# A change to a kernel

A Trainium2 kernel in Tile for eight cores. Each change is traced through the code before it is run; then its result is given, and at the end why.

## The inputs

From the reference program:

~~~python
D_MODEL = 1024
BATCH = 1
SEQ = 1024
DEPTH = 2
CTX_LEN = 256
GRID_W = 64
GMLP_HEADS = 4
GMLP_HEAD_DIM = 64
GMLP_CHUNK = 128
W_A = GMLP_HEADS * GMLP_HEAD_DIM
DIFF_HEADS = 4
DIFF_HEAD_DIM = 64
DIFF_V_DIM = 2 * DIFF_HEAD_DIM
W_B = DIFF_HEADS * DIFF_V_DIM
CONV_GROUPS = 4
CONV_GROUP_DIM = 64
CONV_WIDTH = 3
W_C = CONV_GROUPS * CONV_GROUP_DIM
D_MIX = W_A + W_B + W_C
D_IN = 3 * W_A + 4 * W_B + 4 * W_C
KV_START = 3 * W_A + W_B
KV_END = KV_START + 2 * W_B
Q_BLOCK = 128
ROPE_BASE = 10000.0
ROPE_PAIRS = DIFF_HEAD_DIM // 4
EPS = 1e-6
kernel_name = "hybrid_parallel_heads_dit_trunk"
_drawn_inputs = setup_float32
def setup_float32(seed: int = 0) -> dict:
    key = jax.random.key(0)
    ks = jax.random.split(key, 24)
    f32 = jnp.float32
    nrm = lambda k, shape, s: jax.random.normal(k, shape, f32) * s
    return {
        "x": nrm(ks[0], (BATCH, SEQ, D_MODEL), 1.0),
        "c": nrm(ks[1], (BATCH, D_MODEL), 1.0),
        "ctx": nrm(ks[2], (BATCH, CTX_LEN, D_MODEL), 1.0),
        "c_ctx": nrm(ks[3], (D_MODEL,), 1.0),
        "w_mod": nrm(ks[4], (DEPTH, D_MODEL, 3 * D_MODEL), 0.5 * D_MODEL ** -0.5),
        "b_mod": nrm(ks[5], (DEPTH, 3 * D_MODEL), 0.02),
        "norm_g": 1.0 + nrm(ks[6], (DEPTH, D_MODEL), 0.02),
        "w_in": nrm(ks[7], (DEPTH, D_MODEL, D_IN), D_MODEL ** -0.5),
        "w_out": nrm(ks[8], (DEPTH, D_MIX, D_MODEL), D_MIX ** -0.5),
        "sgu_norm_g": 1.0 + nrm(ks[9], (DEPTH, W_A), 0.02),
        "sgu_w": nrm(ks[10], (DEPTH, GMLP_HEADS, GMLP_CHUNK, GMLP_CHUNK), GMLP_CHUNK ** -0.5),
        "sgu_b": 1.0 + nrm(ks[11], (DEPTH, GMLP_HEADS, GMLP_CHUNK), 0.02),
        "lambda_q1": nrm(ks[12], (DEPTH, DIFF_HEAD_DIM), 0.1),
        "lambda_k1": nrm(ks[13], (DEPTH, DIFF_HEAD_DIM), 0.1),
        "lambda_q2": nrm(ks[14], (DEPTH, DIFF_HEAD_DIM), 0.1),
        "lambda_k2": nrm(ks[15], (DEPTH, DIFF_HEAD_DIM), 0.1),
        "subln_g": 1.0 + nrm(ks[16], (DEPTH, DIFF_V_DIM), 0.02),
        "conv_w": nrm(ks[17], (DEPTH, CONV_WIDTH, W_C), CONV_WIDTH ** -0.5),
        "conv_b": nrm(ks[18], (DEPTH, W_C), 0.02),
        "final_g": 1.0 + nrm(ks[19], (D_MODEL,), 0.02),
    }
def setup_float32(seed=0):
    import zlib
    import numpy as np
    out = dict(_drawn_inputs(seed))
    spreads = {}
    factors = {'ctx': 2.97,
     'norm_g': 6.203,
     'sgu_norm_g': 64.0,
     'sgu_b': 64.0,
     'lambda_q1': 7.455,
     'lambda_k1': 5.764,
     'lambda_q2': 6.372,
     'lambda_k2': 8.0,
     'subln_g': 64.0,
     'conv_b': 63.278,
     'final_g': 8.046}
    for name, (base, spread) in spreads.items():
        noise = np.random.default_rng([zlib.crc32(name.encode()), seed]).standard_normal(out[name].shape)
        drawn = base * np.exp(spread * noise) if base else spread * noise
        out[name] = __import__('jax').numpy.asarray(drawn.astype(out[name].dtype))
    for name, factor in factors.items():
        out[name] = (out[name] * factor).astype(out[name].dtype)
    return out
def setup_inputs():
    return {k: jnp.asarray(v).astype(jnp.bfloat16) for k, v in setup_float32(0).items()}
~~~

## The kernel

This version passes the check below. Parts that the changes do not touch are left out, as marked.

~~~python
import math
import numpy as np
import concourse.bass as bass
import concourse.tile as tile
from concourse import mybir
F32 = mybir.dt.float32
BF16 = mybir.dt.bfloat16
ACTF = mybir.ActivationFunctionType
ALU = mybir.AluOpType
AX = mybir.AxisListType
P = 128
NC = 8
D = 1024
KT = 8
TL = 128
TC = 32
T = TL + TC
DEPTH = 2
EPS = 1e-6
WINDOW = 4
WBUFS = 8
ALL8 = ("core_a", "core_b", "hbm")
GROUPS = [list(range(NC))]
COL_Q, COL_K, COL_V = 768, 1280, 1792
COL_U, COL_AV, COL_AZ = 0, 256, 512
COL_BZ, COL_CB, COL_CC, COL_CX, COL_CZ = 2304, 2816, 3072, 3328, 3584
KV_K, KV_V, KV_VC, KV_N = 0, 640, 1152, 1280
def input_shard_spec():
    return {
        "x": (None, ALL8, None),
        "ctx": (None, ALL8, None),
        "w_mod": (None, None, ALL8),
        "b_mod": (None, ALL8),
    }
def _rope_table():
    inv = 10000.0 ** (-np.arange(16, dtype=np.float32) / 16.0)
    tab = np.zeros((NC, P, 2, TL), np.float32)
    tok = np.arange(NC * TL)
    row, col = (tok // 64).astype(np.float32), (tok % 64).astype(np.float32)
    for d in range(P):
        dd = d % 64
        axis, half, pair = dd // 32, (dd % 32) // 16, dd % 16
        ang = ((row if axis == 0 else col) * inv[pair]).astype(np.float32)
        tab[:, d, 0, :] = np.cos(ang).reshape(NC, TL)
        tab[:, d, 1, :] = (np.sin(ang) * (-1.0 if half == 0 else 1.0)).reshape(NC, TL)
    return tab
SHUF = [(i + 16) % 32 for i in range(32)]
def kernel(tc, ins, outs):
    with (
        tc.sbuf_pool(name="const", bufs=1) as cp,
        tc.sbuf_pool(name="wts", bufs=1) as wp,
        tc.sbuf_pool(name="work", bufs=1) as sp,
        tc.psum_pool(name="psS", bufs=2) as psS,
        tc.psum_pool(name="psW", bufs=2) as psW,
        tc.manual_schedule(),
    ):
        _body(tc, ins, outs, cp, wp, sp, psS, psW)
def _sel_table():
    sel = np.zeros((DEPTH * 4, DEPTH, 2, P), np.float32)
    for l in range(DEPTH):
        for ct in range(2):
            for hh in range(2):
                sel[l * 4 + 2 * ct + hh, l, ct, hh * 64 : hh * 64 + 64] = 1.0
    return sel.reshape(DEPTH * 4, DEPTH * 2 * P)
def _body(tc, ins, outs, cp, wp, sp, psS, psW):
# ... lines 66 to 70 left out
    sel_d = nc.inline_tensor(_sel_table(), name="sel_tab")
    halo_d = [nc.dram_tensor(f"halo_d{l}", [NC + 2, 4, 256], F32) for l in range(DEPTH)]
    vnc_d = nc.dram_tensor("vnc_d", [NC * TC, 256], BF16)
    def wbank(dt=F32):
        return psW.tile([P, 512 if dt == F32 else 1024], dt, name="wb", tag="w")
    def stile(name, dt=F32):
        return psS.tile([P, 1536 if dt == F32 else 3072], dt, name=name, tag="S")
    def rsqrt16(eng, y, x):
        shp = list(x.shape)
        n = int(np.prod(shp[1:]))
        t = sp.tile([P, n], F32, name="nwt", tag="nwt%d" % n, bufs=2)
        t = t[0 : shp[0], :]
        eng.tensor_scalar(y.bitcast(I32), x.bitcast(I32), -0.5, float(0x5F3759DF), ALU.mult, ALU.add)
        for c in (3.0, 12.0):
            if n == 1:
                eng.tensor_scalar(t, y, x, y, ALU.mult, ALU.mult)
                eng.tensor_scalar(y, t, -c, y, ALU.add, ALU.mult)
            else:
                eng.tensor_tensor(t, y, y, ALU.mult)
                eng.tensor_tensor(t, t, x, ALU.mult)
                eng.scalar_tensor_tensor(y, t, -c, y, ALU.add, ALU.mult)
    stream = []
    def wdma(dst, src):
        i = sync.dma_start(out=dst, in_=src)
        if len(stream) >= WINDOW:
            tc.add_manual_dep(
                i.ins, stream[-WINDOW].ins.name,
                mybir.DependencyInfo(mybir.DependencyClass.Sync, mybir.DependencyReason.DATA),
                reason="weight stream window",
            )
        stream.append(i)
    wt = {}
    def load_w(l, name, c0, n=512, into=None, off=0):
        if name == "cz":
            t = wp.tile([P, KT, 256], BF16, name=f"w_{name}{l}", tag="wcz")
        elif into is None:
            t = wp.tile([P, KT, 512], BF16, name=f"w_{name}{l}", tag="wbig", bufs=WBUFS)
        else:
            t = into
        nh = 2 if n == 512 else 1
        for a in range(nh):
            ks = slice(a * KT // nh, (a + 1) * KT // nh)
            wdma(t[:, ks, off : off + n], ins["w_in"][l, a * D // nh : (a + 1) * D // nh, c0 : c0 + n].rearrange("(k p) c -> p k c", p=P))
        wt[(l, name)] = t[:, :, off : off + n]
        return t
    def load_wmod(l):
        t = wp.tile([P, KT, 384], BF16, name=f"wmod{l}", tag="wmod")
        for a in range(2):
            wdma(t[:, 4 * a : 4 * a + 4, :], ins["w_mod"][l, a * 512 : a * 512 + 512, :].rearrange("(k p) c -> p k c", p=P))
        return t
    def load_wout(l):
        t = wp.tile([P, KT, D], BF16, name=f"wout{l}", tag="wout")
        for a in range(4):
            wdma(t[:, 2 * a : 2 * a + 2, :], ins["w_out"][l, a * 256 : a * 256 + 256, :].rearrange("(k p) c -> p k c", p=P))
        wt[(l, "out")] = t
    cvec = cp.tile([16, P], BF16, name="cvec")
    sync.dma_start(out=cvec[0:8, :], in_=ins["c"][:, :].rearrange("o (k p) -> (o k) p", p=P))
    sync.dma_start(out=cvec[8:16, :], in_=ins["c_ctx"][:].rearrange("(k p) -> k p", p=P))
    wmod = [load_wmod(0), None]
    xin = sp.tile([P, D], BF16, name="xin")
    act.dma_start(out=xin[:], in_=ins["x"][0])
    cin = sp.tile([TC, D], BF16, name="cin")
    act.dma_start(out=cin[:], in_=ins["ctx"][0])
    vec1 = cp.tile([22, P], BF16, name="vec1")
    act.dma_start(out=vec1[0:16, :], in_=ins["norm_g"][:, :].rearrange("l (k p) -> (l k) p", p=P))
    act.dma_start(out=vec1[16:22, :], in_=ins["b_mod"][:, :].rearrange("l (j p) -> (l j) p", p=P))
    ident = cp.tile([P, P], BF16, name="ident")
    identf = cp.tile([P, P], F32, name="identf")
    ones = cp.tile([P, P], BF16, name="ones")
    onesf = cp.tile([P, P], F32, name="onesf")
    epst = cp.tile([P, 1], F32, name="epst")
    junk = cp.tile([P, 1], F32, name="junk")
    zt = cp.tile([4, 256], F32, name="zt")
    lrhs = cp.tile([P, 2, DEPTH], F32, name="lrhs")
    pool.memset(identf[:], 0.0)
    pool.affine_select(
        out=identf[:], in_=identf[:], compare_op=ALU.not_equal, fill=1.0, base=0,
        pattern=[[-1, P]], channel_multiplier=1,
    )
    dve.memset(ones[:], 1.0)
    dve.memset(onesf[:], 1.0)
    dve.memset(epst[:], EPS)
    dve.memset(zt[:], 0.0)
    dve.memset(lrhs[:], 0.0)
    dve.tensor_copy(ident[:], identf[:])
    vec2 = cp.tile([34, P], BF16, name="vec2")
    pool.dma_start(out=vec2[8:20, :], in_=ins["conv_w"][:, :, :].rearrange("l w (c p) -> (l w c) p", p=P))
    pool.dma_start(out=vec2[20:24, :], in_=ins["conv_b"][:, :].rearrange("l (c p) -> (l c) p", p=P))
    pool.dma_start(out=vec2[24:28, :], in_=ins["sgu_norm_g"][:, :].rearrange("l (c p) -> (l c) p", p=P))
    pool.dma_start(out=vec2[28:30, :], in_=ins["subln_g"][:, :])
    for i, n in enumerate(["lambda_q1", "lambda_k1", "lambda_q2", "lambda_k2"]):
# ... lines 162 to 165 left out
    cs = cp.tile([P, 16], F32, name="cs")
    dve.tensor_copy(cs[:], pv[:, 0:16])
    ce = cp.tile([P, 16], F32, name="ce")
    act.activation(ce[:], cs[:], ACTF.Exp, scale=-1.0)
    dve.tensor_scalar(ce[:], ce[:], 1.0, None, ALU.add)
    dve.reciprocal(ce[:], ce[:])
    silc = cp.tile([P, 2, KT], BF16, name="silc")
    dve.tensor_tensor(silc[:].rearrange("p a k -> p (a k)"), ce[:], cs[:], ALU.mult)
    V1 = cp.tile([P, 22], F32, name="V1")
    V2 = cp.tile([P, 34], F32, name="V2")
    modrow = [cp.tile([6, P], F32, name=f"modrow{l}") for l in range(DEPTH)]
    modall = [cp.tile([48, P], F32, name=f"modall{l}") for l in range(DEPTH)]
    modT = [cp.tile([P, 24, 2], F32, name=f"modT{l}") for l in range(DEPTH)]
    amul = [cp.tile([P, KT, 2], F32, name=f"amul{l}") for l in range(DEPTH)]
    def mod_rows(l):
        pm = wbank()
        for j in range(3):
            for k in range(KT):
                pe.matmul(
                    pm[:, 2 * j : 2 * j + 2], wmod[l][:, k, j * P : (j + 1) * P], silc[:, :, k],
                    start=(k == 0), stop=(k == KT - 1),
                )
        mc = cp.tile([P, 3, 2], F32, name=f"mc{l}")
        dve.tensor_tensor(
            mc[:], pm[:, 0:6].rearrange("p (j c) -> p j c", c=2),
            V1[:, 16 + 3 * l : 19 + 3 * l].unsqueeze(2).to_broadcast([P, 3, 2]), ALU.add,
        )
        pr = wbank()
        pe.transpose(pr[0:6, 0:P], mc[:].rearrange("p j c -> p (j c)"), identf[:])
        dve.tensor_copy(modrow[l][:], pr[0:6, 0:P])
    def mod_finish(l):
        pm = wbank()
        pe.transpose(pm[:, 0:48], modall[l][:], identf[0:48, 0:48])
        dve.tensor_copy(modT[l][:].rearrange("p t c -> p (t c)"), pm[:, 0:48])
        dve.scalar_tensor_tensor(
            amul[l][:], modT[l][:, 8:16, :], 1.0, V1[:, l * 8 : l * 8 + 8].unsqueeze(2).to_broadcast([P, KT, 2]),
            ALU.add, ALU.mult,
        )
    xT = sp.tile([P, KT, T], F32, name="xT")
    pxa = stile("pxa", BF16)
    for k in range(KT):
        pe.transpose(pxa[:, k * TL : (k + 1) * TL], xin[:, k * P : (k + 1) * P], ident[:])
    for k in range(KT):
        pe.transpose(pxa[:, 1024 + k * TC : 1024 + (k + 1) * TC], cin[:, k * P : (k + 1) * P], ident[0:TC, 0:TC])
    pv1 = wbank(BF16)
    pe.transpose(pv1[:, 0:22], vec1[:], ident[0:22, 0:22])
    dve.tensor_copy(V1[:], pv1[:, 0:22])
    dve.tensor_copy(xT[:, :, 0:TL], pxa[:, 0:1024].rearrange("p (k t) -> p k t", t=TL))
    dve.tensor_copy(xT[:, :, TL:T], pxa[:, 1024:1280].rearrange("p (k t) -> p k t", t=TC))
    mod_rows(0)
    with tc.collective(replica_groups=GROUPS, shared_outs=[modall[0][:]], sems=1) as cc:
        cc.remote_dma_broadcast_einops(modall[0][:], modrow[0][:], remote_sem=cc.sems[0], repeat="R c f -> S (R c) f")
        cc.wait_inc(cc.sems[0], 16, acquire=[modall[0][:]])
    sq = sp.tile([P, KT, T], BF16, name="sq")
    sd = sp.tile([P, T], F32, name="sd")
    rstd = sp.tile([P, T], F32, name="rstd")
    xr = sp.tile([P, KT, T], F32, name="xr")
    def ssq_to_rstd(n):
        pss = wbank()
        for k in range(KT):
            pe.matmul(pss[:, 0:n], ones[:], sq[:, k, 0:n], start=(k == 0), stop=(k == KT - 1))
        act.activation(sd[:, 0:n], pss[:, 0:n], ACTF.Sqrt, bias=epst[:], scale=1.0 / D)
        dve.reciprocal(rstd[:, 0:n], sd[:, 0:n])
    act.activation(sq[:], xT[:], ACTF.Square)
    ssq_to_rstd(T)
    for k in range(KT):
        dve.tensor_tensor(xr[:, k, :], xT[:, k, :], rstd[:], ALU.mult)
    load_w(0, "k", COL_K)
    load_w(0, "v", COL_V)
    ropet = cp.tile([P, 2, TL], F32, name="ropet")
    pid_s = sync.partition_id()
    wdma(ropet[:], rope_d[bass.ds(pid_s, 1)].rearrange("o p a t -> (o p) a t"))
    load_w(0, "q", COL_Q)
    load_w(0, "ccx", COL_CC)
    load_w(0, "uv", COL_U)
    t_ = load_w(0, "az", COL_AZ, 256)
    load_w(0, "cb", COL_CB, 256, into=t_, off=256)
    load_w(0, "cz", COL_CZ, 256)
    load_w(0, "bz", COL_BZ)
    wmod[1] = load_wmod(1)
    wsr = cp.tile([P, DEPTH * 4, P], BF16, name="wsr")
    wdma(wsr[:], ins["sgu_w"][:, :, :, :].rearrange("l h p q -> p (l h) q"))
    wsc = cp.tile([TC, 4, P], BF16, name="wsc")
    poff = (pid_s % 4) * TC
    wdma(wsc[:], ins["sgu_w"][0, :, bass.ds(poff, TC), :].rearrange("h p q -> p h q"))
    sgub = cp.tile([8, P], BF16, name="sgub")
    sgubc = cp.tile([4, TC], BF16, name="sgubc")
    sel = cp.tile([8, DEPTH * 2 * P], F32, name="sel")
    selb = cp.tile([8, DEPTH * 2 * P], BF16, name="selb")
    wdma(sgub[:], ins["sgu_b"][:, :, :].rearrange("l h p -> (l h) p"))
    wdma(sgubc[:], ins["sgu_b"][0, :, bass.ds(poff, TC)])
    wdma(sel[:], sel_d[:, :])
    for l in range(DEPTH):
        wdma(halo_d[l][0], zt[:])
        wdma(halo_d[l][NC + 1], zt[:])
    load_wout(0)
    lam_init = [0.8 - 0.6 * math.exp(-0.3 * l) for l in range(DEPTH)]
    hcw = cp.tile([P, 16], F32, name="hcw")
    sub = cp.tile([P, DEPTH], F32, name="sub")
    nlam = cp.tile([P, DEPTH], F32, name="nlam")
    def setup_vectors():
        pv2 = wbank(BF16)
        pe.transpose(pv2[:, 0:34], vec2[:], ident[0:34, 0:34])
        dve.tensor_copy(V2[:], pv2[:, 0:34])
        dve.tensor_scalar(hcw[:], V2[:, 8:24], 0.5, None, ALU.mult)
# ... lines 271 to 282 left out
        lex = cp.tile([P, 2 * DEPTH], F32, name="lex")
# ... lines 284 to 287 left out
    wsT = cp.tile([P, DEPTH * 4, P], BF16, name="wsT")
    wscT = cp.tile([P, 4, TC], BF16, name="wscT")
    bsb = cp.tile([P, DEPTH * 2, P], BF16, name="bsb")
    bsc = cp.tile([P, 2, TC], BF16, name="bsc")
    def setup_sgu():
# ... lines 293 to 305 left out
        for ct in range(2):
            pe.matmul(pc_[:, ct * TC : (ct + 1) * TC], selb[0:4, ct * P : (ct + 1) * P], sgubc[:], start=True, stop=True)
        dve.tensor_copy(bsc[:].rearrange("p i q -> p (i q)"), pc_[:, 0 : 2 * TC])
    for l in range(DEPTH):
        upd = l < DEPTH - 1
        TT = T if upd else TL
        h = sp.tile([P, KT, T], BF16, name="h")
        if l > 0:
            ssq_to_rstd(T)
        else:
            mod_finish(0)
        for k in range(KT):
            if l > 0:
                dve.tensor_tensor(xr[:, k, :], xT[:, k, :], rstd[:], ALU.mult)
            if k % 2 == 0:
                dve.tensor_scalar(
                    h[:, k, 0:TL], xr[:, k, 0:TL], amul[l][:, k, 0:1], modT[l][:, k, 0:1], ALU.mult, ALU.add
                )
            else:
                act.activation(
                    h[:, k, 0:TL], xr[:, k, 0:TL], ACTF.Identity, bias=modT[l][:, k, 0:1], scale=amul[l][:, k, 0:1]
                )
            pool.tensor_scalar(
                h[:, k, TL:T], xr[:, k, TL:T], amul[l][:, k, 1:2], modT[l][:, k, 1:2], ALU.mult, ALU.add
            )
        def proj(dst, w, ntok=T, tok0=0):
            for c in range(w.shape[2] // P):
                for k in range(KT):
                    pe.matmul(
                        dst(c), w[:, k, c * P : (c + 1) * P], h[:, k, tok0 : tok0 + ntok],
                        start=(k == 0), stop=(k == KT - 1),
                    )
        def pair(ps, n):
            return lambda c: ps[:, (c // 2) * 512 + (c % 2) * T : (c // 2) * 512 + (c % 2) * T + n]
        def v3(ps, o):
            return ps[:, o : o + 2 * T].rearrange("p (c t) -> p c t", t=T)
        kvs = sp.tile([P, KV_N], BF16, name="kvs")
        qT = sp.tile([P, 4, T], BF16, name="qT")
        def rope(ps, dst, scale):
            ksh = sp.tile([P, 2, TL], F32, name="ksh", bufs=2)
            dve.stream_shuffle(ksh[:], ps[:, :, 0:TL], SHUF)
            t1 = sp.tile([P, 2, TL], F32, name="t1", bufs=2)
            dve.scalar_tensor_tensor(
                t1[:], ps[:, :, 0:TL], scale, ropet[:, 0:1, :].to_broadcast([P, 2, TL]), ALU.mult, ALU.mult
            )
            t2 = sp.tile([P, 2, TL], F32, name="t2", bufs=2)
            dve.scalar_tensor_tensor(
                t2[:], ksh[:], scale, ropet[:, 1:2, :].to_broadcast([P, 2, TL]), ALU.mult, ALU.mult
            )
            pool.tensor_tensor(dst[:, :, 0:TL], t1[:], t2[:], ALU.add)
        kvl = sp.tile([P, NC, KV_N], BF16, name=f"kvg{l}", tag="kvg")
        ks = kvs[:, KV_K : KV_K + 4 * T].rearrange("p (h t) -> p h t", t=T)
        pk = stile("pk")
        proj(pair(pk, T), wt[(l, "k")])
        for b in range(2):
            ps = v3(pk, b * 512)
            act.copy(ks[:, 2 * b : 2 * b + 2, TL:T], ps[:, :, TL:T])
            rope(ps, ks[:, 2 * b : 2 * b + 2, :], 1.0)
        pvv = stile("pvv")
        for k in range(KT):
            pe.matmul(pvv[:, 0:512], h[:, k, 0:TL], wt[(l, "v")][:, k, :], start=(k == 0), stop=(k == KT - 1))
        proj(lambda c: pvv[:, 512 + c * TC : 512 + (c + 1) * TC], wt[(l, "v")], TC, TL)
        act.copy(kvs[:, KV_V : KV_V + 512], pvv[:, 0:512])
        act.copy(kvs[:, KV_VC : KV_VC + 128], pvv[:, 512:640])
        shared = [kvl[:], halo_d[l][1 : NC + 1]]
        if upd:
            shared += [vnc_d[:, :], modall[l + 1][:]]
        with tc.collective(replica_groups=GROUPS, shared_outs=shared, sems=4 if upd else 2) as cc:
            cc.remote_dma_broadcast_einops(kvl[:], kvs[:], remote_sem=cc.sems[0], repeat="R p f -> S p R f")
            pq = stile("pq")
            proj(pair(pq, TT), wt[(l, "q")], TT)
            for b in range(2):
                ps = v3(pq, b * 512)
                if upd:
                    act.mul(qT[:, 2 * b : 2 * b + 2, TL:T], ps[:, :, TL:T], 0.125)
                rope(ps, qT[:, 2 * b : 2 * b + 2, :], 0.125)
            tb = sp.tile([P, 2, 164], F32, name="tb")
            pc = stile("pc")
            proj(pair(pc, TT), wt[(l, "ccx")], TT)
            ccs = sp.tile([P, 2, T], F32, name="ccs")
            pcc, pcx = v3(pc, 0), v3(pc, 512)
            act.copy(ccs[:, :, 0:TT], pcc[:, :, 0:TT])
            dve.tensor_tensor(tb[:, :, 1 : 1 + TL], pcx[:, :, 0:TL], ccs[:, :, 0:TL], ALU.mult)
            ed = sp.tile([P, 2, 4], F32, name="ed")
# ... lines 390 to 404 left out
            edr = sp.tile([4, 256], F32, name="edr")
            dve.tensor_copy(edr[:], pe_[0:4, 0:256])
            proj(lambda c: pu[:, 1024 + c * T : 1024 + c * T + TT], wt[(l, "uv")][:, :, 0:256], TT)
            vn = sp.tile([P, 256], BF16, name="vn")
            gss = sp.tile([P, 2], F32, name="gss")
            gsq = sp.tile([P, 256], BF16, name="gsq")
            vnc = sp.tile([TC, 256], BF16, name="vnc")
            def vnorm(src, np_, dst, col):
                gv = sp.tile([P, 256], F32, name="gv", bufs=2)
                act.activation(gv[0:np_, :], src, ACTF.Gelu_apprx_tanh)
                act.activation(gsq[0:np_, :], gv[0:np_, :], ACTF.Square, accum_out=gss[0:np_, col : col + 1])
                rs_ = sp.tile([P, 2], F32, name="rs_", bufs=2)
                dve.tensor_scalar(rs_[0:np_, 0:1], gss[0:np_, col : col + 1], 1.0 / 256, EPS, ALU.mult, ALU.add)
                rsqrt16(dve, rs_[0:np_, 1:2], rs_[0:np_, 0:1])
                dve.tensor_scalar(dst, gv[0:np_, :], rs_[0:np_, 1:2], 1.0 / 16, ALU.mult, ALU.mult)
# ... lines 420 to 422 left out
            gu = sp.tile([P, 2, T], F32, name="gu")
# ... lines 424 to 436 left out
            def gate(ps, g2, n):
                th = sp.tile([P, 2, T], F32, name="th", tag="th", bufs=2)
                act.activation(th[:, :, 0:TT], ps[:, :, 0:TT], ACTF.Tanh, scale=0.5)
                dve.scalar_tensor_tensor(g2, th[:, :, 0:TT], 1.0, ps[:, :, 0:TT], ALU.add, ALU.mult)
            uz = sp.tile([P, 2, T], F32, name="uz")
            gate(v3(pz, 0), uz[:, :, 0:TT], 2)
            dve.tensor_tensor(uz[:, :, 0:TT], uz[:, :, 0:TT], gu[:, :, 0:TT], ALU.mult)
            cbz = sp.tile([P, 2, T], F32, name="cbz")
# ... lines 445 to 451 left out
            g2b = sp.tile([P, 4, T], F32, name="g2b")
            for b in range(2):
                gate(v3(pb_, b * 512), g2b[:, 2 * b : 2 * b + 2, 0:TT], 2)
            for b in range(2):
                dve.tensor_scalar(
                    g2b[:, 2 * b : 2 * b + 2, 0:TT], g2b[:, 2 * b : 2 * b + 2, 0:TT], sub[:, l : l + 1], None, ALU.mult
                )
            cc.wait_inc(cc.sems[1], 16, acquire=[halo_d[l][1 : NC + 1]])
            if upd:
                cc.wait_inc(cc.sems[2], 16, acquire=[vnc_d[:, :]])
                cc.wait_inc(cc.sems[3], 16, acquire=[modall[l + 1][:]])
            cc.wait_inc(cc.sems[0], 16, acquire=[kvl[:]])
        for e, j, s in [(1, 0, 0), (0, 129, 2)] + ([(3, 130, 0), (2, 163, 2)] if upd else []):
            sync.dma_start(
                out=tb[:, :, j : j + 1],
                in_=halo_d[l][bass.ds(pid_s + s, 1), e, :].rearrange("o (c p) -> p c o", p=P),
            )
        if upd:
            vnca = sp.tile([P, 256], BF16, name="vnca")
            sync.dma_start(out=vnca[:], in_=vnc_d[bass.ds((pid_s // 4) * P, P), :])
            for nm, c0 in [("k", COL_K), ("v", COL_V), ("q", COL_Q), ("ccx", COL_CC), ("uv", COL_U)]:
                load_w(1, nm, c0)
# ... lines 474 to 478 left out
        y = sp.tile([P, 8, T], BF16, name="y")
        def sgu_mix():
# ... lines 481 to 486 left out
            mxs = sp.tile([P, 2, T], F32, name="mxs")
# ... lines 488 to 505 left out
        def conv():
            W = 162 if upd else 128
            cva = sp.tile([P, 2, 162], F32, name="cva")
            for ct in range(2):
# ... lines 510 to 512 left out
                )
                dve.scalar_tensor_tensor(cva[:, ct, 0:W], tb[:, ct, 0:W], wv(0), cva[:, ct, 0:W], ALU.mult, ALU.add)
                dve.scalar_tensor_tensor(cva[:, ct, 0:W], tb[:, ct, 2 : 2 + W], wv(2), cva[:, ct, 0:W], ALU.mult, ALU.add)
            dve.tensor_tensor(y[:, 6:8, 0:TL], cva[:, :, 0:TL], cbz[:, :, 0:TL], ALU.mult)
            if upd:
                dve.tensor_tensor(y[:, 6:8, TL:T], cva[:, :, 130:162], cbz[:, :, TL:T], ALU.mult)
        def kview(h_, m, r0, r1, t0, t1):
            return kvl[m * 64 : m * 64 + 64, r0:r1, h_ * T + t0 : h_ * T + t1]
        vct = sp.tile([P, 4, NC, TC], BF16, name="vct")
        vcx = sp.tile([P, 2, 512], BF16, name="vcx")
        pool.tensor_copy(vct[:], kvl[:, :, KV_VC : KV_VC + 4 * TC].rearrange("p r (h t) -> p h r t", t=TC))
        def ctx_values():
            vct2 = vct[:].rearrange("p h r t -> p h (r t)")
            pvx = wbank(BF16)
            for kt in range(2):
                for h_ in range(4):
                    pe.transpose(
                        pvx[:, kt * 512 + h_ * P : kt * 512 + (h_ + 1) * P],
                        vct2[:, h_, kt * P : (kt + 1) * P], ident[:],
                    )
            act.copy(vcx[:].rearrange("p a b -> p (a b)"), pvx[:])
        def vtile(kt, h_):
            if kt < NC:
                return kvl[:, kt, KV_V + h_ * P : KV_V + (h_ + 1) * P]
            return vcx[:, kt - NC, h_ * P : (h_ + 1) * P]
        class U:
            pass
        def scores(u, m):
            S = stile("S")
            if u.h == "c":
                for h_ in range(4):
                    pe.matmul(
                        S[h_ * TC : (h_ + 1) * TC, 0:256], qT[m * 64 : m * 64 + 64, h_, TL:T],
                        kview(h_, m, 0, 8, TL, T), start=True, stop=True, tile_position=(m * 64, h_ * TC),
                    )
                n = 256
            else:
                lq = qT[m * 64 : m * 64 + 64, u.h, 0:TL]
                for c in range(2):
                    pe.matmul(S[:, c * 512 : (c + 1) * 512], lq, kview(u.h, m, 4 * c, 4 * c + 4, 0, TL), start=True, stop=True)
                pe.matmul(S[:, 1024:1280], lq, kview(u.h, m, 0, 8, TL, T), start=True, stop=True)
                n = 1280
            nm = sp.tile([P, 1], F32, name="nm", bufs=4)
            dve.tensor_reduce(nm[:], S[:, 0:n], AX.X, ALU.max, negate=True)
            Pm = sp.tile([P, 1280], BF16, name="Pm", bufs=4)
            act.activation(Pm[:, 0:n], S[:, 0:n], ACTF.Exp, bias=nm[:], accum_out=u.sm[:, m : m + 1])
            u.P.append(Pm)
        def norms(u, last=False):
            r = sp.tile([P, 2], F32, name="r", bufs=2)
            dve.reciprocal(r[:], u.sm[:])
            for m in range(2):
                dg = sp.tile([P, P], BF16, name="dg", bufs=4)
                eng = pool if not last else dve
                if m == 0:
                    eng.tensor_scalar(dg[:], ident[:], r[:, 0:1], None, ALU.mult)
                else:
                    eng.tensor_scalar(dg[:], ident[:], r[:, 1:2], nlam[:, l : l + 1], ALU.mult, ALU.mult)
                u.dg.append(dg)
        def turn(u, c0, eng):
            n = min(4, u.kts - c0)
            pa = wbank()
            for j in range(n):
                for m in range(2):
                    pe.matmul(
                        pa[:, j * P : (j + 1) * P], u.P[m][:, (c0 + j) * P : (c0 + j + 1) * P], u.dg[m][:],
                        start=(m == 0), stop=(m == 1),
                    )
            dst = u.aT[:, c0 : c0 + n, :].rearrange("p a b -> p (a b)")
            if eng is act:
                act.copy(dst, pa[:, 0 : n * P])
            else:
                dve.tensor_copy(dst, pa[:, 0 : n * P])
        def values(u, last=False):
            po = wbank()
            if u.h == "c":
                for h_ in range(4):
                    for kt in range(2):
                        pe.matmul(
                            po[h_ * TC : (h_ + 1) * TC, 0:P], u.aT[:, kt, h_ * TC : (h_ + 1) * TC], vtile(NC + kt, h_),
                            start=(kt == 0), stop=(kt == 1), tile_position=(0, h_ * TC),
                        )
            else:
                for kt in range(10):
                    pe.matmul(po[:, 0:P], u.aT[:, kt, :], vtile(kt, u.h), start=(kt == 0), stop=(kt == 9))
            osq = sp.tile([P, P], BF16, name="osq", bufs=2)
            oss = sp.tile([P, 2], F32, name="oss", bufs=2)
            act.activation(osq[:], po[:, 0:P], ACTF.Square, accum_out=oss[:, 0:1])
            oB = sp.tile([P, P], BF16, name="oB", bufs=2)
            act.copy(oB[:], po[:, 0:P])
            u.oB = oB
            eng = dve if last else pool
            eng.tensor_scalar(oss[:, 0:1], oss[:, 0:1], P * EPS, None, ALU.add)
            rsqrt16(eng, oss[:, 1:2], oss[:, 0:1])
            u.dgo = sp.tile([P, P], BF16, name="dgo", bufs=2)
            eng.tensor_scalar(u.dgo[:], ident[:], oss[:, 1:2], None, ALU.mult)
        def finish(u):
            pt = wbank()
            pe.matmul(pt[:, 0:P], u.oB[:], u.dgo[:], start=True, stop=True)
            if u.h == "c":
                dve.tensor_tensor(y[:, 2:6, TL:T], pt[:, 0:P].rearrange("p (a t) -> p a t", t=TC), g2b[:, :, TL:T], ALU.mult)
            else:
                dve.tensor_tensor(y[:, 2 + u.h, 0:TL], pt[:, 0:P], g2b[:, u.h, 0:TL], ALU.mult)
        units = []
        for h_ in [0, "c", 1, 2, 3] if upd else [0, 1, 2, 3]:
            u = U()
            u.h, u.P, u.dg = h_, [], []
            u.kts = 2 if h_ == "c" else 10
            units.append(u)
        side = {0: [ctx_values], 1: [sgu_mix], 2: [conv]}
        prev = pprev = None
        for i, u in enumerate(units):
            u.sm = sp.tile([P, 2], F32, name="sm", bufs=3)
            u.aT = sp.tile([P, 10, P], BF16, name="aT", bufs=2)
            scores(u, 0)
            if prev:
                norms(prev)
            if pprev:
                finish(pprev)
            if prev:
                turn(prev, 0, act)
            scores(u, 1)
            if prev and prev.kts > 4:
                turn(prev, 4, dve)
                turn(prev, 8, dve)
            for f in side.get(i, []):
                f()
            if prev:
                values(prev)
            pprev, prev = prev, u
        u = prev
        norms(u, last=True)
        finish(pprev)
        act.activation(junk[:], epst[:], ACTF.Sqrt)
        turn(u, 0, act)
        turn(u, 4, dve)
        px = stile("px")
        pcol = lambda co: (co // 3) * 512 + (co % 3) * TT
        first = set()
        def oproj(cts):
            for co in range(8):
                for ct in cts:
                    pe.matmul(
                        px[:, pcol(co) : pcol(co) + TT], wt[(l, "out")][:, ct, co * P : (co + 1) * P], y[:, ct, 0:TT],
                        start=(co // 3 not in first), stop=(ct == 5 and co in (2, 5, 7)),
                    )
                    first.add(co // 3)
        turn(u, 8, dve)
        oproj([0, 1, 6, 7])
        values(u, last=True)
        oproj([2, 3, 4])
        finish(u)
        if upd:
            mod_finish(l + 1)
        oproj([5])
        for g in range(3):
# ... lines 668 to 672 left out
            if upd:
                xc = sp.tile([P, 3, TC], F32, name="xc", bufs=2)
# ... lines 675 to 681 left out
    xf = sp.tile([P, KT, TL], BF16, name="xf")
# ... lines 683 to 685 left out
    ob = sp.tile([P, D], BF16, name="ob")
# ... lines 687 to 689 left out
    outg = sp.tile([P, NC, D], BF16, name="outg", tag="kvg")
    with tc.collective(replica_groups=GROUPS, shared_outs=[outg[:]], sems=1) as cc:
        (rs,) = cc.sems
        cc.remote_dma_broadcast_einops(outg[:], ob[:], remote_sem=rs, repeat="R p f -> S p R f")
        cc.wait_inc(rs, 16, acquire=[outg[:]])
    sync.dma_start(out=out[0].rearrange("(r p) f -> p r f", p=P), in_=outg[:])
~~~

## The check

Each version is built for the chip and then run in the instruction-level simulator with its race detector on. The run must end, and the outputs must be finite and agree with the reference within bounds. A version can fail by a data race, a semaphore race, a deadlock, NaN or inf, wrong values, a read of memory that it has not written, or a refusal by the build. The simulator fills memory that was never written with NaN and refuses most reads of bytes that still belong to an earlier tile. Tile gives a tile its slot at its first write; tiles of one tag take their slots in the order in which the code first writes them, while other ready work may be reordered; a deadlock over slots is found when the kernel is built. The race detector takes semaphore waits and drains, with what follows from them, as order. Queue order serves between TensorE's matmuls and transposes, except in the row-tile case below; on another engine it does not order a compute instruction's write after an earlier compute instruction's read, whatever the distance. It also counts as data races, when nothing orders them, two engines on one PSUM bank and 32-partition quadrant, reads included; two matmuls from different row tiles of one tiling mode into one bank and quadrant; and two Pool instructions in which different Q7 cores both read or both write the same 16 partitions, the cores being counted from each operand's start partition. A wait on an engine's compute instruction covers its earlier compute instructions. Most reads of SBUF or PSUM bytes last written under another tensor's name are refused, padding included.

## Change 1, to the kernel above

~~~diff
--- before.py
+++ after.py
@@ -17,7 +17,7 @@
 T = TL + TC
 DEPTH = 2
 EPS = 1e-6
-WINDOW = 4
+WINDOW = 3
 WBUFS = 8
 ALL8 = ("core_a", "core_b", "hbm")
 GROUPS = [list(range(NC))]
@@ -90,15 +90,24 @@
                 eng.tensor_tensor(t, t, x, ALU.mult)
                 eng.scalar_tensor_tensor(y, t, -c, y, ALU.add, ALU.mult)
     stream = []
+    gate_on = []
+    def after(i, j):
+        tc.add_manual_dep(
+            i.ins, j.ins.name,
+            mybir.DependencyInfo(mybir.DependencyClass.Sync, mybir.DependencyReason.DATA),
+            reason="weight stream order",
+        )
     def wdma(dst, src):
         i = sync.dma_start(out=dst, in_=src)
         if len(stream) >= WINDOW:
-            tc.add_manual_dep(
-                i.ins, stream[-WINDOW].ins.name,
-                mybir.DependencyInfo(mybir.DependencyClass.Sync, mybir.DependencyReason.DATA),
-                reason="weight stream window",
-            )
+            after(i, stream[-WINDOW])
+        if gate_on:
+            after(i, gate_on.pop())
         stream.append(i)
+    def warm(n, w=512):
+        pw_ = wbank()
+        for _ in range(n):
+            pe.matmul(pw_[:, 0:w], ones[:], warmsrc[:, 0:w], start=True, stop=True)
     wt = {}
     def load_w(l, name, c0, n=512, into=None, off=0):
         if name == "cz":
@@ -124,8 +133,8 @@
             wdma(t[:, 2 * a : 2 * a + 2, :], ins["w_out"][l, a * 256 : a * 256 + 256, :].rearrange("(k p) c -> p k c", p=P))
         wt[(l, "out")] = t
     cvec = cp.tile([16, P], BF16, name="cvec")
-    sync.dma_start(out=cvec[0:8, :], in_=ins["c"][:, :].rearrange("o (k p) -> (o k) p", p=P))
-    sync.dma_start(out=cvec[8:16, :], in_=ins["c_ctx"][:].rearrange("(k p) -> k p", p=P))
+    act.dma_start(out=cvec[0:8, :], in_=ins["c"][:, :].rearrange("o (k p) -> (o k) p", p=P))
+    act.dma_start(out=cvec[8:16, :], in_=ins["c_ctx"][:].rearrange("(k p) -> k p", p=P))
     wmod = [load_wmod(0), None]
     xin = sp.tile([P, D], BF16, name="xin")
     act.dma_start(out=xin[:], in_=ins["x"][0])
@@ -148,6 +157,8 @@
         pattern=[[-1, P]], channel_multiplier=1,
     )
     dve.memset(ones[:], 1.0)
+    warmsrc = cp.tile([P, 512], BF16, name="warmsrc")
+    dve.memset(warmsrc[:], 0.0)
     dve.memset(onesf[:], 1.0)
     dve.memset(epst[:], EPS)
     dve.memset(zt[:], 0.0)
@@ -171,6 +182,7 @@
     dve.reciprocal(ce[:], ce[:])
     silc = cp.tile([P, 2, KT], BF16, name="silc")
     dve.tensor_tensor(silc[:].rearrange("p a k -> p (a k)"), ce[:], cs[:], ALU.mult)
+    act.activation(junk[:], epst[:], ACTF.Sqrt)
     V1 = cp.tile([P, 22], F32, name="V1")
     V2 = cp.tile([P, 34], F32, name="V2")
     modrow = [cp.tile([6, P], F32, name=f"modrow{l}") for l in range(DEPTH)]
@@ -192,7 +204,7 @@
         )
         pr = wbank()
         pe.transpose(pr[0:6, 0:P], mc[:].rearrange("p j c -> p (j c)"), identf[:])
-        dve.tensor_copy(modrow[l][:], pr[0:6, 0:P])
+        return dve.tensor_copy(modrow[l][:], pr[0:6, 0:P])
     def mod_finish(l):
         pm = wbank()
         pe.transpose(pm[:, 0:48], modall[l][:], identf[0:48, 0:48])
@@ -210,27 +222,31 @@
     pv1 = wbank(BF16)
     pe.transpose(pv1[:, 0:22], vec1[:], ident[0:22, 0:22])
     dve.tensor_copy(V1[:], pv1[:, 0:22])
-    dve.tensor_copy(xT[:, :, 0:TL], pxa[:, 0:1024].rearrange("p (k t) -> p k t", t=TL))
-    dve.tensor_copy(xT[:, :, TL:T], pxa[:, 1024:1280].rearrange("p (k t) -> p k t", t=TC))
-    mod_rows(0)
-    with tc.collective(replica_groups=GROUPS, shared_outs=[modall[0][:]], sems=1) as cc:
-        cc.remote_dma_broadcast_einops(modall[0][:], modrow[0][:], remote_sem=cc.sems[0], repeat="R c f -> S (R c) f")
-        cc.wait_inc(cc.sems[0], 16, acquire=[modall[0][:]])
     sq = sp.tile([P, KT, T], BF16, name="sq")
     sd = sp.tile([P, T], F32, name="sd")
     rstd = sp.tile([P, T], F32, name="rstd")
     xr = sp.tile([P, KT, T], F32, name="xr")
+    xl, xc_ = pxa[:, 0:1024].rearrange("p (k t) -> p k t", t=TL), pxa[:, 1024:1280].rearrange("p (k t) -> p k t", t=TC)
+    act.activation(sq[:, :, 0:TL], xl, ACTF.Square)
+    act.activation(sq[:, :, TL:T], xc_, ACTF.Square)
+    dve.tensor_copy(xT[:, :, 0:TL], xl)
+    dve.tensor_copy(xT[:, :, TL:T], xc_)
     def ssq_to_rstd(n):
         pss = wbank()
         for k in range(KT):
             pe.matmul(pss[:, 0:n], ones[:], sq[:, k, 0:n], start=(k == 0), stop=(k == KT - 1))
         act.activation(sd[:, 0:n], pss[:, 0:n], ACTF.Sqrt, bias=epst[:], scale=1.0 / D)
         dve.reciprocal(rstd[:, 0:n], sd[:, 0:n])
-    act.activation(sq[:], xT[:], ACTF.Square)
+    load_w(0, "k", COL_K)
+    mrow = mod_rows(0)
     ssq_to_rstd(T)
     for k in range(KT):
         dve.tensor_tensor(xr[:, k, :], xT[:, k, :], rstd[:], ALU.mult)
-    load_w(0, "k", COL_K)
+    with tc.collective(replica_groups=GROUPS, shared_outs=[modall[0][:]], sems=1) as cc:
+        cc.remote_dma_broadcast_einops(modall[0][:], modrow[0][:], remote_sem=cc.sems[0], repeat="R c f -> S (R c) f")
+        cc.wait_inc(cc.sems[0], 16, acquire=[modall[0][:]])
+    warm(14)
+    gate_on.append(mrow)
     load_w(0, "v", COL_V)
     ropet = cp.tile([P, 2, TL], F32, name="ropet")
     pid_s = sync.partition_id()
@@ -238,27 +254,28 @@
     load_w(0, "q", COL_Q)
     load_w(0, "ccx", COL_CC)
     load_w(0, "uv", COL_U)
-    t_ = load_w(0, "az", COL_AZ, 256)
-    load_w(0, "cb", COL_CB, 256, into=t_, off=256)
-    load_w(0, "cz", COL_CZ, 256)
-    load_w(0, "bz", COL_BZ)
-    wmod[1] = load_wmod(1)
     wsr = cp.tile([P, DEPTH * 4, P], BF16, name="wsr")
-    wdma(wsr[:], ins["sgu_w"][:, :, :, :].rearrange("l h p q -> p (l h) q"))
     wsc = cp.tile([TC, 4, P], BF16, name="wsc")
     poff = (pid_s % 4) * TC
-    wdma(wsc[:], ins["sgu_w"][0, :, bass.ds(poff, TC), :].rearrange("h p q -> p h q"))
     sgub = cp.tile([8, P], BF16, name="sgub")
     sgubc = cp.tile([4, TC], BF16, name="sgubc")
     sel = cp.tile([8, DEPTH * 2 * P], F32, name="sel")
     selb = cp.tile([8, DEPTH * 2 * P], BF16, name="selb")
-    wdma(sgub[:], ins["sgu_b"][:, :, :].rearrange("l h p -> (l h) p"))
-    wdma(sgubc[:], ins["sgu_b"][0, :, bass.ds(poff, TC)])
-    wdma(sel[:], sel_d[:, :])
-    for l in range(DEPTH):
-        wdma(halo_d[l][0], zt[:])
-        wdma(halo_d[l][NC + 1], zt[:])
-    load_wout(0)
+    def load_rest():
+        t_ = load_w(0, "az", COL_AZ, 256)
+        load_w(0, "cb", COL_CB, 256, into=t_, off=256)
+        load_w(0, "cz", COL_CZ, 256)
+        load_w(0, "bz", COL_BZ)
+        wmod[1] = load_wmod(1)
+        wdma(wsr[:], ins["sgu_w"][:, :, :, :].rearrange("l h p q -> p (l h) q"))
+        wdma(wsc[:], ins["sgu_w"][0, :, bass.ds(poff, TC), :].rearrange("h p q -> p h q"))
+        wdma(sgub[:], ins["sgu_b"][:, :, :].rearrange("l h p -> (l h) p"))
+        wdma(sgubc[:], ins["sgu_b"][0, :, bass.ds(poff, TC)])
+        wdma(sel[:], sel_d[:, :])
+        for l in range(DEPTH):
+            wdma(halo_d[l][0], zt[:])
+            wdma(halo_d[l][NC + 1], zt[:])
+        load_wout(0)
     lam_init = [0.8 - 0.6 * math.exp(-0.3 * l) for l in range(DEPTH)]
     hcw = cp.tile([P, 16], F32, name="hcw")
     sub = cp.tile([P, DEPTH], F32, name="sub")
@@ -312,8 +329,10 @@
         h = sp.tile([P, KT, T], BF16, name="h")
         if l > 0:
             ssq_to_rstd(T)
+            warm(8)
         else:
             mod_finish(0)
+        hc = sp.tile([P, KT, TC], F32, name="hc")
         for k in range(KT):
             if l > 0:
                 dve.tensor_tensor(xr[:, k, :], xT[:, k, :], rstd[:], ALU.mult)
@@ -325,9 +344,16 @@
                 act.activation(
                     h[:, k, 0:TL], xr[:, k, 0:TL], ACTF.Identity, bias=modT[l][:, k, 0:1], scale=amul[l][:, k, 0:1]
                 )
-            pool.tensor_scalar(
-                h[:, k, TL:T], xr[:, k, TL:T], amul[l][:, k, 1:2], modT[l][:, k, 1:2], ALU.mult, ALU.add
-            )
+            if k % 4 == 3:
+                g = slice(k - 3, k + 1)
+                dve.tensor_tensor(hc[:, g, :], xr[:, g, TL:T], amul[l][:, g, 1:2].to_broadcast([P, 4, TC]), ALU.mult)
+                dve.tensor_tensor(h[:, g, TL:T], hc[:, g, :], modT[l][:, g, 1:2].to_broadcast([P, 4, TC]), ALU.add)
+        kvl = sp.tile([P, NC, KV_N], BF16, name=f"kvg{l}", tag="kvg")
+        shared = [kvl[:], halo_d[l][1 : NC + 1]]
+        if upd:
+            shared += [vnc_d[:, :], modall[l + 1][:]]
+        coll = tc.collective(replica_groups=GROUPS, shared_outs=shared, sems=4 if upd else 2)
+        cc = coll.__enter__()
         def proj(dst, w, ntok=T, tok0=0):
             for c in range(w.shape[2] // P):
                 for k in range(KT):
@@ -341,7 +367,7 @@
             return ps[:, o : o + 2 * T].rearrange("p (c t) -> p c t", t=T)
         kvs = sp.tile([P, KV_N], BF16, name="kvs")
         qT = sp.tile([P, 4, T], BF16, name="qT")
-        def rope(ps, dst, scale):
+        def rope(ps, dst, scale, eng):
             ksh = sp.tile([P, 2, TL], F32, name="ksh", bufs=2)
             dve.stream_shuffle(ksh[:], ps[:, :, 0:TL], SHUF)
             t1 = sp.tile([P, 2, TL], F32, name="t1", bufs=2)
@@ -352,25 +378,32 @@
             dve.scalar_tensor_tensor(
                 t2[:], ksh[:], scale, ropet[:, 1:2, :].to_broadcast([P, 2, TL]), ALU.mult, ALU.mult
             )
-            pool.tensor_tensor(dst[:, :, 0:TL], t1[:], t2[:], ALU.add)
-        kvl = sp.tile([P, NC, KV_N], BF16, name=f"kvg{l}", tag="kvg")
+            eng.tensor_tensor(dst[:, :, 0:TL], t1[:], t2[:], ALU.add)
         ks = kvs[:, KV_K : KV_K + 4 * T].rearrange("p (h t) -> p h t", t=T)
         pk = stile("pk")
-        proj(pair(pk, T), wt[(l, "k")])
+        dk, wk = pair(pk, T), wt[(l, "k")]
+        for k in range(KT):
+            for c in range(2):
+                pe.matmul(
+                    dk(c), wk[:, k, c * P : (c + 1) * P], h[:, k, :], start=(k == 0 and c == 0), stop=(k == KT - 1 and c == 1)
+                )
+        for c in range(2, 4):
+            for k in range(KT):
+                pe.matmul(dk(c), wk[:, k, c * P : (c + 1) * P], h[:, k, :], start=(k == 0), stop=(k == KT - 1))
         for b in range(2):
             ps = v3(pk, b * 512)
             act.copy(ks[:, 2 * b : 2 * b + 2, TL:T], ps[:, :, TL:T])
-            rope(ps, ks[:, 2 * b : 2 * b + 2, :], 1.0)
+            rope(ps, ks[:, 2 * b : 2 * b + 2, :], 1.0, dve)
         pvv = stile("pvv")
         for k in range(KT):
             pe.matmul(pvv[:, 0:512], h[:, k, 0:TL], wt[(l, "v")][:, k, :], start=(k == 0), stop=(k == KT - 1))
         proj(lambda c: pvv[:, 512 + c * TC : 512 + (c + 1) * TC], wt[(l, "v")], TC, TL)
         act.copy(kvs[:, KV_V : KV_V + 512], pvv[:, 0:512])
-        act.copy(kvs[:, KV_VC : KV_VC + 128], pvv[:, 512:640])
-        shared = [kvl[:], halo_d[l][1 : NC + 1]]
-        if upd:
-            shared += [vnc_d[:, :], modall[l + 1][:]]
-        with tc.collective(replica_groups=GROUPS, shared_outs=shared, sems=4 if upd else 2) as cc:
+        vcopy = act.copy(kvs[:, KV_VC : KV_VC + 128], pvv[:, 512:640])
+        if l == 0:
+            gate_on.append(vcopy)
+            load_rest()
+        if True:
             cc.remote_dma_broadcast_einops(kvl[:], kvs[:], remote_sem=cc.sems[0], repeat="R p f -> S p R f")
             pq = stile("pq")
             proj(pair(pq, TT), wt[(l, "q")], TT)
@@ -378,7 +411,7 @@
                 ps = v3(pq, b * 512)
                 if upd:
                     act.mul(qT[:, 2 * b : 2 * b + 2, TL:T], ps[:, :, TL:T], 0.125)
-                rope(ps, qT[:, 2 * b : 2 * b + 2, :], 0.125)
+                rope(ps, qT[:, 2 * b : 2 * b + 2, :], 0.125, pool)
             tb = sp.tile([P, 2, 164], F32, name="tb")
             pc = stile("pc")
             proj(pair(pc, TT), wt[(l, "ccx")], TT)
@@ -461,6 +494,7 @@
                 cc.wait_inc(cc.sems[2], 16, acquire=[vnc_d[:, :]])
                 cc.wait_inc(cc.sems[3], 16, acquire=[modall[l + 1][:]])
             cc.wait_inc(cc.sems[0], 16, acquire=[kvl[:]])
+        coll.__exit__(None, None, None)
         for e, j, s in [(1, 0, 0), (0, 129, 2)] + ([(3, 130, 0), (2, 163, 2)] if upd else []):
             sync.dma_start(
                 out=tb[:, :, j : j + 1],
@@ -518,8 +552,8 @@
                 dve.tensor_tensor(y[:, 6:8, TL:T], cva[:, :, 130:162], cbz[:, :, TL:T], ALU.mult)
         def kview(h_, m, r0, r1, t0, t1):
             return kvl[m * 64 : m * 64 + 64, r0:r1, h_ * T + t0 : h_ * T + t1]
-        vct = sp.tile([P, 4, NC, TC], BF16, name="vct")
-        vcx = sp.tile([P, 2, 512], BF16, name="vcx")
+        vct = sp.tile([P, 4, NC, TC], BF16, name="vct", tag="cin")
+        vcx = sp.tile([P, 2, 512], BF16, name="vcx", tag="xin")
         pool.tensor_copy(vct[:], kvl[:, :, KV_VC : KV_VC + 4 * TC].rearrange("p r (h t) -> p h r t", t=TC))
         def ctx_values():
             vct2 = vct[:].rearrange("p h r t -> p h (r t)")
@@ -562,11 +596,10 @@
             dve.reciprocal(r[:], u.sm[:])
             for m in range(2):
                 dg = sp.tile([P, P], BF16, name="dg", bufs=4)
-                eng = pool if not last else dve
                 if m == 0:
-                    eng.tensor_scalar(dg[:], ident[:], r[:, 0:1], None, ALU.mult)
+                    dve.tensor_scalar(dg[:], ident[:], r[:, 0:1], None, ALU.mult)
                 else:
-                    eng.tensor_scalar(dg[:], ident[:], r[:, 1:2], nlam[:, l : l + 1], ALU.mult, ALU.mult)
+                    dve.tensor_scalar(dg[:], ident[:], r[:, 1:2], nlam[:, l : l + 1], ALU.mult, ALU.mult)
                 u.dg.append(dg)
         def turn(u, c0, eng):
             n = min(4, u.kts - c0)
@@ -595,19 +628,20 @@
                 for kt in range(10):
                     pe.matmul(po[:, 0:P], u.aT[:, kt, :], vtile(kt, u.h), start=(kt == 0), stop=(kt == 9))
             osq = sp.tile([P, P], BF16, name="osq", bufs=2)
-            oss = sp.tile([P, 2], F32, name="oss", bufs=2)
-            act.activation(osq[:], po[:, 0:P], ACTF.Square, accum_out=oss[:, 0:1])
-            oB = sp.tile([P, P], BF16, name="oB", bufs=2)
-            act.copy(oB[:], po[:, 0:P])
+            act.activation(osq[:], po[:, 0:P], ACTF.Square, accum_out=oss[:, u.i : u.i + 1])
+            oB = sp.tile([P, P], BF16, name="oB", bufs=5)
+            dve.tensor_copy(oB[:], po[:, 0:P])
             u.oB = oB
-            eng = dve if last else pool
-            eng.tensor_scalar(oss[:, 0:1], oss[:, 0:1], P * EPS, None, ALU.add)
-            rsqrt16(eng, oss[:, 1:2], oss[:, 0:1])
-            u.dgo = sp.tile([P, P], BF16, name="dgo", bufs=2)
-            eng.tensor_scalar(u.dgo[:], ident[:], oss[:, 1:2], None, ALU.mult)
+        oss = sp.tile([P, 5], F32, name="oss", bufs=2)
+        orr = sp.tile([P, 5], F32, name="orr", bufs=2)
+        def orstd(i0, i1):
+            dve.tensor_scalar(oss[:, i0:i1], oss[:, i0:i1], P * EPS, None, ALU.add)
+            rsqrt16(dve, orr[:, i0:i1], oss[:, i0:i1])
         def finish(u):
+            dgo = sp.tile([P, P], BF16, name="dgo", bufs=2)
+            dve.tensor_scalar(dgo[:], ident[:], orr[:, u.i : u.i + 1], None, ALU.mult)
             pt = wbank()
-            pe.matmul(pt[:, 0:P], u.oB[:], u.dgo[:], start=True, stop=True)
+            pe.matmul(pt[:, 0:P], u.oB[:], dgo[:], start=True, stop=True)
             if u.h == "c":
                 dve.tensor_tensor(y[:, 2:6, TL:T], pt[:, 0:P].rearrange("p (a t) -> p a t", t=TC), g2b[:, :, TL:T], ALU.mult)
             else:
@@ -615,36 +649,35 @@
         units = []
         for h_ in [0, "c", 1, 2, 3] if upd else [0, 1, 2, 3]:
             u = U()
-            u.h, u.P, u.dg = h_, [], []
+            u.h, u.P, u.dg, u.i = h_, [], [], len(units)
             u.kts = 2 if h_ == "c" else 10
             units.append(u)
         side = {0: [ctx_values], 1: [sgu_mix], 2: [conv]}
-        prev = pprev = None
+        prev = None
         for i, u in enumerate(units):
             u.sm = sp.tile([P, 2], F32, name="sm", bufs=3)
             u.aT = sp.tile([P, 10, P], BF16, name="aT", bufs=2)
             scores(u, 0)
             if prev:
                 norms(prev)
-            if pprev:
-                finish(pprev)
-            if prev:
                 turn(prev, 0, act)
             scores(u, 1)
             if prev and prev.kts > 4:
-                turn(prev, 4, dve)
+                turn(prev, 4, act)
                 turn(prev, 8, dve)
             for f in side.get(i, []):
                 f()
             if prev:
                 values(prev)
-            pprev, prev = prev, u
+            prev = u
         u = prev
-        norms(u, last=True)
-        finish(pprev)
+        norms(u)
         act.activation(junk[:], epst[:], ACTF.Sqrt)
         turn(u, 0, act)
         turn(u, 4, dve)
+        orstd(0, u.i)
+        for v in units[:-1]:
+            finish(v)
         px = stile("px")
         pcol = lambda co: (co // 3) * 512 + (co % 3) * TT
         first = set()
@@ -656,9 +689,10 @@
                         start=(co // 3 not in first), stop=(ct == 5 and co in (2, 5, 7)),
                     )
                     first.add(co // 3)
-        turn(u, 8, dve)
+        turn(u, 8, act)
         oproj([0, 1, 6, 7])
-        values(u, last=True)
+        values(u)
+        orstd(u.i, u.i + 1)
         oproj([2, 3, 4])
         finish(u)
         if upd:
~~~

### Trace

1. The hunks in diff order.
- `WINDOW` goes from 4 to 3.
- `gate_on`, `after` and `warm` are new. `warm` takes a `wbank()` tile (tag "w", 2 slots) and writes zeros into it.
- The `cvec` loads move from sync to act.
- `warmsrc` is new: [P,512] BF16, 1024 B.
- A second `junk` Sqrt is added, and `mod_rows` returns its last copy.
- `sq` is now squared from PSUM `pxa`. The k weight load, `mod_rows(0)` and the modall collective move.
- `load_rest()` takes the later loads and is called after the V copy.
- `hc` ([P,8,32] F32) replaces the Pool modulation of context tokens.
- The layer collective is entered by hand before the K projection and exited after the waits.
- K projection for c=0,1 is interleaved over k in one bank, and the K rope's add goes to DVE.
- `vct` and `vcx` take tags "cin" and "xin".
- `norms` runs on DVE. `oss` and `orr` become [P,5], `oB` gets 5 buffers, `orstd` is new, `dgo` moves into `finish`, and the unit loop is reordered.

2. Window and gate. `if len(stream) >= WINDOW: after(i, stream[-WINDOW])`: DMA 0, 1 and 2 are free, DMA 3 waits for DMA 0, and each later one waits for three back. Every edge points backwards. `gate_on.pop()` is used once by the first half of "v", which then waits for `mrow`. Does `mrow` need anything later on sync? It needs `wmod[0]` (the first two sync DMAs), `silc` (`cvec`, now on act) and `V1` (`vec1`, on act). All of these are issued earlier, so no cycle forms.

The second gate is `vcopy`, popped by the first "az" DMA. `vcopy` needs `pvv`, hence `h`, `modall[0]` and `wt[(0,"v")]`. None of those is loaded in `load_rest`.

3. Does anything read `load_rest` data before it is traced? The printed lines between the loop's start and the call use only "k", "v" and `ropet`. `az`, `cb`, `cz`, `bz`, `wmod[1]`, `wsr`, `sgub`, `sel` and `wout` are used later, or in setup bodies whose call sites are in unprinted lines after the call. `pid_s` and `poff` are still computed before use. `wmod` has one slot: `wmod[1]` waits for `mod_rows(0)`, which is traced earlier. `wbig` holds k, v, q, ccx, uv, az/cb, bz: 7 of 8 slots, and k of layer 1 is the eighth.

4. `warm`. Lhs `ones[:]` is [128,128] BF16, rhs `warmsrc` is [128,512], and the output is 512 fp32, exactly one bank. `dve.memset(warmsrc[:], 0.0)` comes before the first call. Slots of tag "w" alternate: `pv1` 0, `pm` 1, `pr` 0, `pss` 1, `pw_` 0, `mod_finish`'s `pm` 1. Each is released by an earlier-traced reader; `pw_` has no reader and is freed after its own matmuls. In layer 1, `warm(8)` follows `pss` alike. No slot cycle.

5. `pxa` is read by both ACT and DVE. `xl` is 1024 bf16 = 2048 B, bank 0 of the tile; `xc_` covers 512 B in bank 1. ACT squares and DVE copies touch the same banks. Would read-against-read be counted? Both are accesses of one tile, and Tile serializes two engines on one bank within a tensor. The same holds for `po`, read by ACT Square and then by `dve.tensor_copy(oB...)`. Values agree: `xT` was an fp32 copy of the same bf16 numbers.

6. Modulation of context. At k=3, `g` = 0..3: `xr[:, g, TL:T]` is [P,4,32] and `amul[:, g, 1:2]` is broadcast to [P,4,32]. In layer 1, `xr` for k 0..3 is written in the same loop before the group op. At k=7, `g` = 4..7. Both SBUF inputs start at partition 0, so the quadrant rule for two-input Vector operations is satisfied. All of `h[:, :, TL:T]` is written before `pk` reads it.

7. Interleaved K projection. `dk(0)` is columns 0:160 and `dk(1)` is 160:320, one bank. At k=0, c=0 the start flag clears the written-bits of the whole bank. Does c=1, k=0 without start add stale data? The Trainium skill's PSUM page says a matmul without `first_mm` overwrites where the bit is clear, and that later groups on disjoint columns may rely on this. Columns 160:320 had their bits cleared and nothing has written them since, so the product overwrites. For k=1..7 both accumulate. c=2 and c=3 lie in bank 1 as complete sequential groups: c=3's start clears bits of a finished sum, not its data.

8. Early collective entry. `coll.__enter__()` yields the same `cc`; `__exit__` comes after the four waits (two in layer 1). In layer 0, `kvl`'s slot is fresh. In layer 1, kvg1 takes the only slot after kvg0's readers, which are all traced in layer 0. `halo_d[l][0]` and `[NC + 1]` are now zeroed inside the open collective. Does that overlap the shared rows? Those are `[1 : NC + 1]`, rows 1..8, while the zeros go to rows 0 and 9. The halo reads follow on sync after the exit. Semaphore indices 0..3 and their wait counts of 16 are unchanged. How entry is lowered cannot be seen in these lines, but the operations moved inside are ordinary ones of kinds already present there, plus HWDGE loads.

9. Shared tags. `cin` is [32,1024] BF16 = 2048 B per partition, and `vct` is 4·8·32·2 = 2048 B. `xin` and `vcx` are both 2048 B. Last readers of `cin` and `xin` are the PE transposes at the start. `vct` is written whole by the Pool copy and `vcx` whole by `act.copy` of 1024 elements, before any reads. No stale byte is reached.

10. Space. Removed: 4096 B for `vct` and `vcx`. Added: `warmsrc` 1024, `hc` 1024, three more `oB` at 256 = 768, plus small `orr`, `oss`, `nwt4`, `nwt3` (under 300 B even when padded). The total falls by roughly 1 KB. PSUM stays at 6 + 2 banks.

11. Unit loop, layer 0, indices 0..4 for 0, c, 1, 2, 3. i=0: scores only. i=1: scores(c,0), norms(0), turn(0,0), scores(c,1), turn(0,4), turn(0,8), values(0). i=2: the c unit has kts=2, so one turn only, then values(c). i=4: values of index 3. Then for `u` = index 4: norms, turn 0, turn 4, `orstd(0, 4)`. Are columns 0..3 of `oss` written? values ran for indices 0, 1, 2, 3, so yes. `orstd(4, 5)` follows `values(u)`. Layer 1 uses 0..2 and then 3.

12. `rsqrt16` with n=4 takes the tensor branch: y0, then (x·y²−3)·y and (x·y²−12)·y, giving 16·rsqrt, the same scale as the n=1 branch. `t` is [P,4], matching. n=3 serves layer 1.

13. `oB` needs four live tiles, then a fifth; 5 buffers are enough. In layer 1 a slot is freed by layer 0's `finish`. `Pm` 4, `dg` 4, `aT` 2: unit i's are consumed in iteration i+1, before unit i+2 needs them. In the finish loop DVE runs dgo0, y0, dgo1, y1; y0 waits for PE's `pt`, which waits only for dgo0 and `oB`. No mutual wait.

14. `y` before `oproj`. Columns 2, 3, 4 and the context part of 2:6 come from `finish(v)` for all but the last unit, before `oproj([2, 3, 4])`. `y[:, 5, 0:TL]` comes from `finish(u)` before `oproj([5])`. `norms` on DVE uses two fp32 pointer scalars, which share a dtype as required. 

15. Weighing. No printed line yields a certain failure. The riskiest new access is `dk(1)` accumulating without its own start, closed by `start=(k == 0 and c == 0)` clearing the whole bank first. What remains uncertain is the hand-entered collective with gated loads inside. The forecast is that the version passes.

Verdict before the run: it passes the check (chance of passing: 84 in 100).

### Result

The version passed the check.

## Why change 1 passed

A near version was refused by the build:

~~~text
ValueError: Not enough space for pool "work" with 100.03125 kb per partition, max_allocated=0 in MemoryType.SB. There was 99.6875 kb per partition left
Pool allocated at kernel.py:66
~~~

From that version to this one:

~~~diff
--- before.py
+++ after.py
@@ -553,6 +553,6 @@
         def kview(h_, m, r0, r1, t0, t1):
             return kvl[m * 64 : m * 64 + 64, r0:r1, h_ * T + t0 : h_ * T + t1]
-        vct = sp.tile([P, 4, NC, TC], BF16, name="vct")
-        vcx = sp.tile([P, 2, 512], BF16, name="vcx")
+        vct = sp.tile([P, 4, NC, TC], BF16, name="vct", tag="cin")
+        vcx = sp.tile([P, 2, 512], BF16, name="vcx", tag="xin")
         pool.tensor_copy(vct[:], kvl[:, :, KV_VC : KV_VC + 4 * TC].rearrange("p r (h t) -> p h r t", t=TC))
         def ctx_values():
~~~

The pass rests first on SBUF space, the tightest margin that a run shows. The near version, where `vct` and `vcx` had slots of their own, was refused: pool "work" wanted 100.03125 kb per partition and 99.6875 kb was left, 352 bytes too few.

The two lines that differ give them `tag="cin"` and `tag="xin"`. By the language's slot rule, tiles of one tag share slots sized to the largest. `cin` and `xin` take 2 × 1024 = 2048 bytes per partition, `vct` 4 × 8 × 32 × 2 = 2048 and `vcx` 2 × 512 × 2 = 2048. So neither slot grows and 4096 bytes go: 96.03125 kb, which leaves 3.65625 kb.

Sharing is safe because the last printed readers of `xin` and `cin` are the early PE transposes into `pxa`, while `pool.tensor_copy(vct[:], ...)` and `act.copy(vcx[:]...)` write their tiles whole before they are read.

The other risk is the K projection, where two sums stay open in one bank. `start=(k == 0 and c == 0)` is the only start there. The Trainium skill's PSUM page says it clears the whole bank's written-bits, so c=1 first overwrites and then accumulates on its own columns. No run shows this interleaved order with a start on each group.

On a chip. No chip run of this version is shown, and a pass in the simulator leaves that open.

The trace in hindsight. The forecast was right. Step 10 decided the space: 1024 + 1024 + 768 plus about 192 of small tiles is roughly 3008 bytes added against 4096 removed, about 1 KB net; step 9 closed the shared bytes and step 7 the bank.

Two steps hold false statements. Step 11, "i=0: scores only": `side` also runs `ctx_values` there, and the sequences for i=1 and i=2 leave out `sgu_mix` and `conv`, which run before `values`. Step 13, "waits only for dgo0 and `oB`": `pt` also waits for its `wbank` slot, the first for the copy of `turn(u, 0, act)`; that copy is earlier, so no cycle follows.

Step 4's slot numbers assume that the left-out lines before `cs` take no bank. The pass settles step 8's doubt about the hand-entered collective, for this check only.

To carry over. When a change adds tiles to a nearly full SBUF pool and re-tags others to share slots, add up the bytes gained and saved, then check that the old tile's last reader precedes the new tile's first write and that the new tile is fully written before it is read.
